# A change to a kernel

A Trainium2 kernel in raw Bass. Each change is traced through the code before it is run; then its result is given, and at the end why.

## The inputs

From the reference program:

~~~python
D_MODEL = 1024
BATCH = 1
SEQ = 256
DEPTH = 2
CTX_LEN = 256
GRID_W = 64
N_MIXERS = 2
N_LAYERS_A = (DEPTH + 1) // 2
N_LAYERS_B = DEPTH // 2
BRANCH_WIDTH = D_MODEL
DA_HEAD_DIM = 64
DA_HEADS = BRANCH_WIDTH // (2 * DA_HEAD_DIM)
DA_QK_WIDTH = DA_HEADS * 2 * DA_HEAD_DIM
DA_IN_WIDTH = 2 * DA_QK_WIDTH + 2 * BRANCH_WIDTH
GQ_HEAD_DIM = 128
GQ_HEADS = BRANCH_WIDTH // GQ_HEAD_DIM
GQ_KV_HEADS = 2
GQ_Q_WIDTH = GQ_HEADS * GQ_HEAD_DIM
GQ_KV_WIDTH = GQ_KV_HEADS * GQ_HEAD_DIM
GQ_IN_WIDTH = GQ_Q_WIDTH + 2 * GQ_KV_WIDTH + BRANCH_WIDTH
ROPE_THETA = 10000.0
Q_BLOCK = 128
NORM_EPS = 1e-6
DEPTH_2 = 1
CHUNK = 64
HEAD_DIM = 64
MIX_WIDTH = D_MODEL
A_WIDTH = MIX_WIDTH // 2
B_WIDTH = MIX_WIDTH - A_WIDTH
A_HEADS = A_WIDTH // HEAD_DIM
B_HEADS = B_WIDTH // HEAD_DIM
KV_LATENT = 128
IDX_HEADS = 4
IDX_DIM = 32
TOPK_MAX = 256
NUM_BUCKETS = 32
MAX_DISTANCE = 128
ROPE_BASE = 10000.0
RMS_EPS = 1e-6
GN_EPS = 1e-5
IN_WIDTH = sum(IN_SIZES)
_drawn_inputs = setup_inputs
def setup_inputs(seed=0):
    out = dict(first_inputs(seed))
    for name, value in second_inputs(seed + 1).items():
        if name != "x":
            out[name + "_2"] = value
    return out
def setup_inputs(seed=0):
    import zlib
    import numpy as np
    out = dict(_drawn_inputs(seed))
    spreads = {}
    factors = {'b_qk_g': 3.729,
     'q_norm_w_2': 8.0,
     'k_norm_w_2': 8.0,
     'kv_norm_w_2': 8.0,
     'rel_bias_2': 14.674,
     'ret_gn_w_2': 103.063,
     'ret_gn_b_2': 93.225,
     'norm2_w_2': 13.773}
    for name, (base, spread) in spreads.items():
        noise = np.random.default_rng([zlib.crc32(name.encode()), seed]).standard_normal(out[name].shape)
        drawn = base * np.exp(spread * noise) if base else spread * noise
        out[name] = __import__('jax').numpy.asarray(drawn.astype(out[name].dtype))
    for name, factor in factors.items():
        out[name] = (out[name] * factor).astype(out[name].dtype)
    return out
~~~

## The kernel

This version passes the check below. Parts that the changes do not touch are left out, as marked.

~~~python
import math
from contextlib import ExitStack
import concourse.bass as bass
from concourse import mybir
F32 = mybir.dt.float32
F32R = mybir.dt.float32r
ALU = mybir.AluOpType
ACTF = mybir.ActivationFunctionType
AX_X = mybir.AxisListType.X
P = 128
D = 1024
KT = D // P
XT = 2
NT = 4
COLS = 512
HALF_KT = 4
# ... lines 17 to 28 left out
class Sequence:
    def __init__(self, moved):
        self.moved, self.count, self.last = moved, {}, None
    def note(self, ins, sem):
        self.count[sem.name] = self.count.get(sem.name, 0) + 1
        self.last = (sem, self.count[sem.name])
    def freed(self, ins, name):
        self.last = self.moved(name)
def halves_plan():
    plan = []
    for stage, chunks in (("ada0", 4), ("in0", 8), ("ada0g", 2), ("ada1", 6), ("out0", 2), ("in1", 5), ("out1", 2),
                          ("in2", 6), ("out2", 2)):
# ... lines 41 to 51 left out
    if stage in ("in0", "out0") or (stage, chunk) == ("in1", 2):
# ... lines 53 to 59 left out
def banks_plan():
    order = {b: [] for b in range(8)}
    place = {}
    def put(name, bank):
        place[name] = (bank, len(order[bank]))
# ... lines 65 to 73 left out
    def norm(stage):
        for k in range(KT):
            put((stage, k), 2 + k % 4)
# ... lines 77 to 93 left out
    for stage, c, t, part in BESIDE_ATTENTION0:
# ... lines 95 to 151 left out
def block_kernel(nc, a, out):
    halves = halves_plan()
    half_no = {key: g for g, key in enumerate(halves)}
    place = banks_plan()
    ctx = ExitStack()
    with ctx:
        def sb(name, shape, dt=F32):
            return ctx.enter_context(nc.sbuf_tensor(name, shape, dt))
        def sem(name):
            return ctx.enter_context(nc.semaphore(name))
        xs = sb("xs", [P, NT, D])
        with ExitStack() as parts:
            act_hi = parts.enter_context(nc.sbuf_tensor("act_hi", [P, KT, NT * P], F32R))
            act_lo = parts.enter_context(nc.sbuf_tensor("act_lo", [P, KT, NT * P], F32R))
# ... lines 166 to 174 left out
        gate0 = sb("gate0", [P, 2, D])
        sc = sb("sc", [P, 8, COLS])
        ident = sb("ident", [P, P])
        vecs = sb("vecs", [P, P])
        cols = sb("cols", [P, P])
# ... lines 180 to 184 left out
        mod = sb("mod", [P, 2, 2, KT, 2])
        zero = sb("zero", [P, 1])
# ... lines 187 to 196 left out
        ss = sb("ss", [P, 256])
# ... lines 198 to 203 left out
        gate1 = kT[:].rearrange("p h n -> p (h n)")[:, 3 * D:4 * D]
        mrow = qT[:].rearrange("p h n -> p (h n)")[:, 0:3 * D]
        xn = zbuf
        y_tok = vbuf
# ... lines 208 to 235 left out
        psum = ctx.enter_context(nc.psum_tensor("psum", [P, 8, COLS], F32))
        toep_dram = nc.dram_tensor("toep_scratch", (HEADS, COLS), F32, kind="Internal").ap()
        landed = [sem(f"raw_landed{i}") for i in range(RING)]
        s_whi, s_wlo, s_wused = sem("w_hi_ready"), sem("w_lo_ready"), sem("w_first_half_used")
        full = [sem(f"bank{b}_full") for b in range(8)]
        free = [sem(f"bank{b}_free") for b in range(8)]
        s_v, s_a, s_g = sem("vector_seq"), sem("scalar_seq"), sem("pool_seq")
        s_cin, s_xin, s_par, s_par1, s_par2 = sem("consts_in"), sem("x_in"), sem("params_in"), sem("ada1_params_in"), sem("block2_in")
        s_cst = sem("cstat_ready")
        s_mod = sem("mod_rows_ready")
        s_silu = sem("silu_exp")
        s_silu_v = sem("silu_cols")
        s_xn, s_h, s_act = sem("xn_ready"), sem("act_hi_ready"), sem("act_ready")
        s_rot, s_attn = sem("rot_ready"), sem("attn_in_ready")
        s_mx, s_ex, s_comb, s_pt = sem("max_ready"), sem("exp_ready"), sem("probs_ready"), sem("probsT_ready")
        s_tanh, s_sq = sem("tanh_ready"), sem("square_sum_ready")
        s_powin, s_powout = sem("mean_ready"), sem("rstd_ready")
        s_tok = sem("gated_ready")
        s_rinv = sem("rinv_ready")
        s_lamin, s_lamout = sem("lambda_sums"), sem("lambda_exps")
        s_toep, s_toepw, s_toepr, s_idx = sem("toep_ready"), sem("toep_written"), sem("toep_read"), sem("idx_relu_ready")
        s_store = sem("stored")
# ... lines 258 to 263 stand in the diff
        N_PAR = 13
        mrow1 = act_lo_f32[:, 0:3 * D]
        mrow0g = gate0[:, 0, :]
        k_flat = kT[:].rearrange("p h n -> p (h n)")
        ss_norm = {("norm0", t): t for t in range(NT)}
        ss_norm.update({("norm1", t): 4 + t for t in range(NT)})
        ss_norm.update({("norm2", t): 8 + t for t in range(XT)})
        ss_norm.update({("norm3", t): 10 + t for t in range(XT)})
# ... lines 272 to 274 left out
        def half_src(stage, c, h):
            rows = slice(h * HALF_KT * P, (h + 1) * HALF_KT * P)
# ... lines 277 to 305 left out
        for g, (stage, c, h) in enumerate(halves):
# ... lines 307 to 317 left out
        for g, (stage, c, h) in enumerate(halves):
            n_landed[g % RING] += 32 if stage == "gu" else 16
            landed_at[g] = n_landed[g % RING]
        act_base, n = {}, 0
        for stage, count in (("norm0", 8), ("turn_o0", 8), ("norm1", 8), ("turn_o1", 4), ("norm2", 8),
                             ("turn_o2", 4), ("norm3", 8), ("hidden", 2 * FFN_STEPS)):
# ... lines 324 to 326 left out
        norm_tiles = {"norm0": NT, "norm1": NT, "norm2": XT, "norm3": XT}
# ... lines 328 to 348 left out
        def bank(name, n=COLS):
# ... lines 350 to 352 left out
        def _(sp):
# ... lines 354 to 376 left out
            for g in range(RING, len(halves)):
# ... lines 378 to 383 left out
                if halves[g] == ("in2", 2, 0):
                    sp.wait_ge(s_xn, xn_base["norm2"] + XT)
# ... lines 386 to 397 left out
            for t in range(XT):
                sp.wait_ge(s_outr, 2 * (t + 1))
                sp.dma_start(out[0, t * P:(t + 1) * P, :], xs[:, t, :]).then_inc(s_store, 16)
# ... lines 401 to 403 left out
        def bank_free(name):
            return free[place[name][0]]
        def finished(name):
            b, n = place[name]
            return full[b], n + 1
        def moved(name):
            b, n = place[name]
            return free[b], n + 1
        def tile_cols(t, n=1):
            return slice(t * P, (t + n) * P)
        def last_unit(stage):
            c = GEMM_CHUNKS[stage] - 1
            return (stage, c, gemm_tiles(stage, c)[-1])
        NORM_COLS = {"norm2": C_N1, "norm3": C_N2}
        h_base, n = {}, 0
        for stage, count in (("norm0", 8), ("turn_o0", 8), ("norm1", 8), ("turn_o1", 4), ("norm2", 8),
# ... lines 420 to 426 stand in the diff
        before_act = {"norm0": None, "turn_o0": "in0", "norm1": "out0", "turn_o1": "in1", "norm2": "out1",
                      "turn_o2": "in2", "norm3": "out2"}
        rot_units = ([("turn0", c, t) for c in range(4) for t in range(NT)]
                     + [("turn1", c, t) for c in range(3) for t in gemm_tiles("in1", c)]
                     + [("turn_qa", t) for t in range(XT)] + [("turn_qb", t) for t in range(XT)]
                     + [("turn_kb", t) for t in range(XT)])
# ... lines 433 to 435 left out
        z_first0, z_first1 = half_no[("in0", 6, 0)], half_no[("in1", 3, 0)]
        sq_order = ([("norm0", t) for t in range(NT)] + [("sub", t) for t in range(NT)]
                    + [("norm1", t) for t in range(NT)]
                    + [("qk1", c, t) for c in range(3) for t in gemm_tiles("in1", c)]
                    + [("norm2", t) for t in range(XT)] + [("qa", t) for t in range(XT)]
                    + [("lat", t) for t in range(XT)] + [("ka", t) for t in range(XT)]
                    + [("gn", t) for t in range(XT)] + [("norm3", t) for t in range(XT)])
        sq_no = {name: n for n, name in enumerate(sq_order)}
        @block.tensor
        def _(pe):
# ... lines 446 to 449 left out
                return psum[:, b, :]
            def act_ready(stage, c, t, k):
                src = act_of[stage]
                if c:
                    return
# ... lines 455 to 460 stand in the diff
                name = (stage, c, t)
                o = begin(name) if parts[0] == 0 else psum[:, place[name][0], :]
                g0 = half_no[(stage, c, 0)]
                n = half_width(g0)
                for h in parts:
                    pe.wait_ge(s_wlo, g0 + h + 1)
                    hi, lo = w_view(w_hi, g0 + h), w_view(w_lo, g0 + h)
                    for kk in range(HALF_KT):
                        k = h * HALF_KT + kk
                        act_ready(stage, c, t, k)
                        x_hi, x_lo = act_hi[:, k, tile_cols(t)], act_lo[:, k, tile_cols(t)]
                        pe.matmul(o[:, 0:n], x_hi, hi[:, kk, :], start=(k == 0), stop=False)
                        pe.matmul(o[:, 0:n], x_hi, lo[:, kk, :], start=False, stop=False)
                        mm = pe.matmul(o[:, 0:n], x_lo, hi[:, kk, :], start=False, stop=(k == KT - 1))
# ... lines 475 to 508 left out
            def norm(stage):
                for t in range(norm_tiles[stage]):
                    pe.wait_ge(s_xn, xn_base[stage] + t + 1)
                for k in range(KT):
                    o = begin((stage, k))
                    for t in range(norm_tiles[stage]):
                        mm = pe.transpose(o[:, tile_cols(t)], xn[:, t, k * P:(k + 1) * P], ident[:])
                    mm.then_inc(bank_full((stage, k)), 1)
# ... lines 517 to 766 left out
        def _(act):
            seq = Sequence(moved)
            done_halves = [0]
            def split_through(g):
                while done_halves[0] <= min(g, len(halves) - 1):
                    n = done_halves[0]
                    act.wait_ge(landed[n % RING], landed_at[n])
                    if n >= RING:
                        act.wait_ge(*released[n - RING])
                    seq.note(act.activation(w_hi[:, n % RING, 0:half_size(n)], raw[:, n % RING, 0:half_size(n)],
                                             ACTF.Copy).then_inc(s_whi, 1), s_whi)
                    done_halves[0] += 1
            def run_chunk(stage, c, unit, before_norm=False):
# ... lines 780 to 786 stand in the diff
                    split_through(g0 + 4)
            def square_sum(name, src, dst_junk, accum=None):
                act.wait_ge(*seq.last)
                if accum is None:
                    ins = act.activation(dst_junk, src, ACTF.Square)
                else:
# ... lines 793 to 823 stand in the diff
                    for h in range(2):
                        act.wait_ge(*finished((stage, t, h)))
                        ps = psum[:, place[(stage, t, h)][0], :].rearrange("p (k n) -> p k n", k=HALF_KT)
                        seq.note(act.activation(act_hi[:, h * HALF_KT:(h + 1) * HALF_KT, tile_cols(t)], ps,
                                                 ACTF.Copy).then_inc(s_h, 1), s_h)
            def move(dst, name, n=COLS, scale=1.0, wait_for=None):
# ... lines 830 to 832 left out
                src = psum[:, place[name][0], 0:n]
                if len(dst.shape) == 3:
                    src = src.rearrange("p (k n) -> p k n", k=dst.shape[1])
                seq.freed(act.activation(dst, src, ACTF.Copy, scale=scale).then_inc(bank_free(name), 1), name)
            def tanh_half(dst, name, n=COLS):
                act.wait_ge(*finished(name))
                seq.note(act.activation(dst, psum[:, place[name][0], 0:n], ACTF.Tanh, scale=0.5).then_inc(s_tanh, 1), s_tanh)
            act.wait_ge(s_cin, 16 * N_CIN)
            seq.note(act.activation(silu_t[:, 1, :], silu_t[:, 0, :], ACTF.Tanh, scale=0.5).then_inc(s_silu, 1), s_silu)
            for t in range(XT):
                act.dma_start(xs[:, t, :], a["x"][0, t * P:(t + 1) * P, :]).then_inc(s_xin, 16)
                act.dma_start(xs[:, XT + t, :], a["ctx"][0, t * P:(t + 1) * P, :]).then_inc(s_xin, 16)
            split_through(2)
            act.wait_ge(s_xin, 16 * NT)
            for t in range(NT):
                square_sum(("norm0", t), xs[:, t, :], sc[:, 2 * (t % 2):2 * (t % 2) + 2, :].rearrange("p a n -> p (a n)"),
                           ss[:, t:t + 1])
            for c in range(4):
                run_chunk("ada0", c, lambda c, t: move(mrow[:, c * COLS:(c + 1) * COLS], ("ada0", c, 0)))
# ... lines 852 to 858 stand in the diff
                dst = (qT if c < 2 else kT)[:, 4 * (c % 2):4 * (c % 2) + 4, tile_cols(t)]
                move(dst, name, scale=0.125 if c < 2 else 1.0)
            def unit0(c, t):
                n = c * NT + t
                if 2 <= n < 2 + len(turned):
                    move_turned(turned[n - 2])
                if c in (4, 5):
                    move(vbuf[:, t, (c - 4) * COLS:(c - 3) * COLS], ("in0", c, t))
            for c in range(6):
                run_chunk("in0", c, unit0)
            def exp0(p):
# ... lines 870 to 874 left out
                for s in range(2):
                    b = place[("s0", p, s)][0]
                    seq.freed(act.activation(sc[:, 2 * (p % 2) + s, 0:n], psum[:, b, 0:n], ACTF.Exp,
                                                 bias=nmax[:, p % 2, s:s + 1], accum_out=rsum[:, p % 2, s:s + 1]).then_inc(bank_free(("s0", p, s)), 1), ("s0", p, s))
# ... lines 879 to 895 left out
            for p in range(NT * HEADS):
# ... lines 897 to 904 left out
                if p in SPLITS_BESIDE0:
                    split_through(done_halves[0])
                if p in SUB_AT:
                    sub_squares(SUB_AT.index(p))
            out0(NT * HEADS - 1)
            beside0(NT * HEADS - 1)
            sub_squares(NT - 1)
            act.wait_ge(s_powin, pow_at[("sub", NT - 2)][0] + 1)
            to_feature("turn_o0", range(NT - 1))
            def out_unit(stage, c, t):
# ... lines 915 to 924 stand in the diff
                    to_feature("turn_o0", range(NT - 1, NT))
            def norm_square(stage, t, base):
                act.wait_ge(s_res, base + t + 1)
                square_sum((stage, t), xs[:, t, :],
                           sc[:, 2 * (t % 2):2 * (t % 2) + 2, :].rearrange("p a n -> p (a n)"),
                           ss[:, ss_norm[(stage, t)]:ss_norm[(stage, t)] + 1])
            run_chunk("out0", 0, unit_out0)
            def unit_last0(c, t):
                out_unit("out0", c, t)
                if t >= 2:
# ... lines 935 to 943 stand in the diff
            def move_turned1(name):
                _, c, t = name
                if c < 2:
                    move(qT[:, 4 * c:4 * c + 4, tile_cols(t)], name, scale=float(P) ** -0.5)
                else:
                    move(kT[:, 0:2, tile_cols(t)], name, n=256)
            def unit1(c, t):
# ... lines 951 to 955 left out
                ps = psum[:, place[name][0], :]
                if n >= 2:
                    act.wait_ge(s_powin, pow_at[("qk1", *units1[n - 2])][0] + 1)
                if c == 2:
                    seq.note(act.activation(vbuf[:, t, 0:256], ps[:, 256:512], ACTF.Copy).then_inc(s_a, 1), s_a)
# ... lines 961 to 966 left out
            def exp1(p):
# ... lines 968 to 971 left out
                seq.freed(act.activation(sc[:, p % 2, :], psum[:, b, :], ACTF.Exp, bias=nmax[:, p % 2, 0:1],
                                             accum_out=rsum[:, p % 2, 0:1]).then_inc(bank_free(("s1", p)), 1), ("s1", p))
            exp1(0)
            z_units1 = [(c, t) for c in (3, 4) for t in range(XT)]
            for p in range(XT * HEADS):
# ... lines 977 to 981 left out
                if p % 4 == 3:
                    c, t = z_units1[p // 4]
                    tanh_half(zbuf[:, t, (c - 3) * COLS:(c - 2) * COLS], ("in1", c, t))
                if p == 6:
                    split_through(z_first1 + 3)
                if p == 8:
                    split_through(z_first1 + 4)
            split_through(half_no[("out1", 0, 0)] + 2)
# ... lines 990 to 997 stand in the diff
                name = ("in2", c, t)
                ps = psum[:, place[name][0], :]
                if c == 0:
                    act.wait_ge(*finished(name))
                    square_sum(("qa", t), ps, sc[:, 5 + t, :])
                elif c == 1:
                    act.wait_ge(*finished(name))
                    seq.note(act.activation(iq[:, t, :], ps[:, 128:256], ACTF.Copy).then_inc(s_a, 1), s_a)
                    seq.note(act.activation(ik4[:, t, :].rearrange("p (r d) -> p r d", r=4),
                                             ps[:, 256:288].unsqueeze(1).broadcast_to((P, 4, 32)), ACTF.Copy).then_inc(s_a, 1), s_a)
                    seq.note(act.activation(iw[:, t, :], ps[:, 288:292], ACTF.Copy, scale=0.5).then_inc(s_a, 1), s_a)
                    square_sum(("lat", t), ps[:, 0:P], z_flat[:, 0:P], ss[:, ss_lat + t:ss_lat + t + 1])
                elif c == 2:
                    move(qaT[:, :, tile_cols(t)], ("turn_qa", t), scale=0.125)
                elif c == 3:
                    for u in range(XT if t == 0 else 0):
# ... lines 1014 to 1016 left out
                        seq.note(act.activation(cT[:, tile_cols(u)], tp[:, 0:P], ACTF.Copy,
                                                 scale=cols[:, C_KV:C_KV + 1]).then_inc(s_a, 1), s_a)
                        seq.note(act.activation(iqT[:, tile_cols(u)], tp[:, P:2 * P], ACTF.Copy).then_inc(s_a, 1), s_a)
                        seq.freed(act.activation(ikT[:, tile_cols(u)], tp[:, 2 * P:3 * P], ACTF.Copy).then_inc(bank_free(nm), 1), nm)
# ... lines 1021 to 1041 left out
            for p in range(8):
                act.wait_ge(s_mx, (NT + XT) * HEADS + p + 1)
                for e in range(2):
                    v = sc[:, p % 2, 256 * e:256 * e + 256]
                    seq.note(act.activation(v, v, ACTF.Exp, bias=nmax[:, p % 2, e:e + 1],
                                             accum_out=rsum[:, p % 2, e:e + 1]).then_inc(s_ex if e else s_a, 1), s_ex if e else s_a)
# ... lines 1048 to 1064 left out
            def hidden_hi(j):
                for t in range(XT):
# ... lines 1067 to 1069 left out
                    ps = psum[:, 6 + t, 0:256].rearrange("p (k n) -> p k n", k=2)
# ... lines 1071 to 1082 left out
        def _(pool):
# ... lines 1084 to 1086 left out
            for dst, src in ((sel[:], a["k_sel"]), (rope_a[:], a["k_rope_a"]),
# ... lines 1088 to 1096 left out
                pool.dma_start(dst, src).then_inc(s_par, 16)
# ... lines 1098 to 1106 left out
            for t in range(NT):
                pool.wait_ge(*moved(("in0", 6, t)))
                pool.wait_ge(*moved(("in0", 7, t)))
                z = zbuf[:, t, :].rearrange("p (h d) -> p h d", d=P)
                seq.note(pool.tensor_tensor(z, z, subln[:].unsqueeze(1).broadcast_to((P, HEADS, P)), ALU.mult).then_inc(s_zg, 1), s_zg)
            for t in range(NT):
# ... lines 1113 to 1116 left out
                seq.note(pool.tensor_tensor(o, o, rstd[:, n:n + HEADS].unsqueeze(2).broadcast_to((P, HEADS, P)), ALU.mult).then_inc(s_og, 1), s_og)
            powers_through(("norm3", XT - 1))
        @block.vector
        def _(dve):
            seq = Sequence(moved)
            done_halves = [0]
            def split_through(g):
                while done_halves[0] <= min(g, len(halves) - 1):
                    n = done_halves[0]
                    r = slice(0, half_size(n))
                    dve.wait_ge(s_whi, n + 1)
                    seq.note(dve.tensor_tensor(w_lo[:, n % RING, r], raw[:, n % RING, r],
                                                w_hi[:, n % RING, r].bitcast(F32), ALU.subtract).then_inc(s_wlo, 1), s_wlo)
                    done_halves[0] += 1
            def run_chunk(stage, c, unit, before_norm=False):
# ... lines 1132 to 1138 stand in the diff
                    split_through(g0 + 4)
            def free_bank(name):
                dve.wait_ge(*seq.last)
                seq.freed(dve.tensor_copy(ss[0:1, 255:256], psum[0:1, place[name][0], 0:1]).then_inc(bank_free(name), 1), name)
            def mean_power(key, sums, width, scale, eps=EPS):
                i, n, w = pow_at[key]
                assert i == seq.count.get(s_powin.name, 0) and w == width, key
                seq.note(dve.tensor_scalar(ms[:, n:n + w], sums, scale, eps, ALU.mult, ALU.add).then_inc(s_powin, 1), s_powin)
            def rs(key):
                i, n, w = pow_at[key]
                dve.wait_ge(s_powout, i + 1)
                return rstd[:, n:n + w]
            def squares(name):
                dve.wait_ge(s_sq, sq_no[name] + 1)
            def norm_in(stage):
                tiles = norm_tiles[stage]
                for t in range(tiles):
                    squares((stage, t))
                    n0 = ss_norm[(stage, t)]
                    mean_power((stage, t), ss[:, n0:n0 + 1], 1, 1.0 / D)
# ... lines 1159 to 1173 stand in the diff
                    for h in range(2):
                        name = (stage, t, h)
                        dve.wait_ge(s_h, h_base[stage] + 2 * t + h + 1)
                        ps = psum[:, place[name][0], :].rearrange("p (k n) -> p k n", k=HALF_KT)
                        r = slice(h * HALF_KT, (h + 1) * HALF_KT)
                        seq.freed(dve.tensor_tensor(act_lo[:, r, tile_cols(t)], ps,
                                                        act_hi[:, r, tile_cols(t)].bitcast(F32), ALU.subtract).then_inc(bank_free(name), 1), name)
            def rope(src, table, heads, half, dst, src_name=None, on_done=None):
# ... lines 1182 to 1186 left out
                x, ta, tb, o = v(src), v(sc[:, 3, :]), v(sc[:, 4, :]), v(dst)
                dve.wait_ge(*seq.last)
                seq.note(dve.tensor_tensor(ta, x, full_cos, ALU.mult).then_inc(s_v, 1), s_v)
                seq.note(dve.tensor_tensor(tb[:, :, 0, :], x[:, :, 1, :], one_sin, ALU.mult).then_inc(s_v, 1), s_v)
                ins = dve.tensor_tensor(tb[:, :, 1, :], x[:, :, 0, :], one_sin, ALU.mult)
                if src_name:
                    seq.freed(ins.then_inc(bank_free(src_name), 1), src_name)
                else:
                    seq.note(ins.then_inc(s_v, 1), s_v)
                dve.wait_ge(*seq.last)
                seq.note(dve.tensor_tensor(o[:, :, 0, :], ta[:, :, 0, :], tb[:, :, 0, :], ALU.subtract).then_inc(s_v, 1), s_v)
                seq.note(dve.tensor_tensor(o[:, :, 1, :], ta[:, :, 1, :], tb[:, :, 1, :], ALU.add).then_inc(s_rot, 1), s_rot)
# ... lines 1199 to 1204 left out
            seq.note(dve.scalar_tensor_tensor(out=silu_t[:, 1, :], in0=silu_t[:, 1, :], scalar=1.0,
                                               in1=silu_t[:, 0, :], op0=ALU.add, op1=ALU.mult).then_inc(s_v, 1), s_v)
# ... lines 1207 to 1209 left out
            seq.freed(dve.tensor_copy(cols[:, 0:N_COLS], psum[:, place[("cols",)][0], 0:N_COLS]).then_inc(bank_free(("cols",)), 1), ("cols",))
            dve.wait_ge(*seq.last)
            seq.note(dve.tensor_copy(c_hi[:], cols[:, 0:16]).then_inc(s_v, 1), s_v)
            dve.wait_ge(*seq.last)
            seq.note(dve.tensor_tensor(c_lo[:], cols[:, 0:16], c_hi[:].bitcast(F32), ALU.subtract).then_inc(s_v, 1), s_v)
            dve.wait_ge(*seq.last)
            for g in range(4):
                src = (c_hi[:].bitcast(F32) if g < 2 else c_lo[:])[:, 8 * (g % 2):8 * (g % 2) + 8]
                seq.note(dve.tensor_copy(cstat[:, :, 32 * g:32 * g + 32], src.unsqueeze(2).broadcast_to((P, KT, 32))).then_inc(s_cst if g == 3 else s_v, 1), s_cst if g == 3 else s_v)
# ... lines 1219 to 1223 left out
            seq.note(dve.tensor_tensor(prod, pairs[:, :, 0, :], pairs[:, :, 1, :], ALU.mult).then_inc(s_v, 1), s_v)
            dve.wait_ge(*seq.last)
            seq.note(dve.tensor_reduce(lam_s[:, 0:2], prod, AX_X, ALU.add).then_inc(s_lamin, 1), s_lamin)
            def mod_sums(l):
                nm = (f"mod{l}",)
                dve.wait_ge(*finished(nm))
                ps = psum[:, place[nm][0], 0:32].rearrange("p (w k s) -> p w k s", w=2, k=KT)
                b = cols[:, C_ADAB + 24 * l:C_ADAB + 24 * l + 16].rearrange("p (w k) -> p w k", w=2)
                for w in range(2):
                    ins = dve.tensor_tensor(mod[:, l, 1 - w], ps[:, w], b[:, w].unsqueeze(2).broadcast_to((P, KT, 2)), ALU.add)
                    if w:
                        seq.freed(ins.then_inc(bank_free(nm), 1), nm)
                    else:
                        seq.note(ins.then_inc(s_v, 1), s_v)
                dve.wait_ge(*seq.last)
                g = cols[:, C_PRE + 8 * l:C_PRE + 8 * l + 8].unsqueeze(2).broadcast_to((P, KT, 2))
                seq.note(dve.scalar_tensor_tensor(out=mod[:, l, 0], in0=mod[:, l, 0], scalar=1.0, in1=g,
                                                   op0=ALU.add, op1=ALU.mult).then_inc(s_mod, 1), s_mod)
            for c in range(4):
                run_chunk("ada0", c, lambda c, t: None)
            mod_sums(0)
            dve.wait_ge(s_lamout, 1)
# ... lines 1246 to 1252 stand in the diff
                    dve.wait_ge(*finished(name))
                    ps = psum[:, place[name][0], :]
                    rot_free(("turn0", c, t))
                    if t < XT:
                        rope(ps, (rope_a[:, 0, t, :], rope_a[:, 1, t, :]), 8, 32, rot_buf(("turn0", c, t)), name)
                    else:
                        seq.note(dve.tensor_copy(rot_buf(("turn0", c, t)), ps).then_inc(s_rot, 1), s_rot)
# ... lines 1260 to 1268 left out
            def comb0(p):
                n = NT * P if p < XT * HEADS else XT * P
                dve.wait_ge(*moved(("s0", p, 0)))
                dve.wait_ge(*moved(("s0", p, 1)))
                r = rinv[:, p % 2, :]
                if p >= 2:
                    dve.wait_ge(*moved(("pv0", p - 2)))
                seq.note(dve.reciprocal(r[:, 0:2], rsum[:, p % 2, :]).then_inc(s_v, 1), s_v)
                dve.wait_ge(*seq.last)
                seq.note(dve.scalar_tensor_tensor(out=r[:, 2:3], in0=r[:, 1:2], scalar=neg_lambda,
                                                   in1=rsum[:, p % 2, 0:1], op0=ALU.mult, op1=ALU.mult).then_inc(s_v, 1), s_v)
# ... lines 1280 to 1282 left out
                seq.note(dve.scalar_tensor_tensor(out=sc[:, 4 + p % 2, 0:n], in0=sc[:, 2 * (p % 2) + 1, 0:n],
                                                   scalar=r[:, 2:3], in1=sc[:, 2 * (p % 2), 0:n],
                                                   op0=ALU.mult, op1=ALU.add).then_inc(s_comb, 1), s_comb)
# ... lines 1286 to 1291 left out
            def sub_mean(t):
                squares(("sub", t))
                n0 = 32 + 8 * t
                src = squares0[:, t] if t < NT - 1 else sc[:, 0:2, :].rearrange("p a (h d) -> p (a h) d", d=P)
# ... lines 1296 to 1322 left out
            dve.wait_ge(*finished(("gate1", 0, 1)))
# ... lines 1324 to 1326 left out
            for c in range(2):
                nm = ("gate1", 0, c)
                r = slice(c * COLS, (c + 1) * COLS)
                seq.freed(dve.tensor_tensor(gate1[:, r], psum[:, place[nm][0], :], k_flat[:, r], ALU.add).then_inc(bank_free(nm), 1), nm)
                dve.wait_ge(*seq.last)
                seq.note(dve.tensor_tensor(gate1[:, r], gate1[:, r], k_flat[:, D + c * COLS:D + (c + 1) * COLS], ALU.mult).then_inc(s_v, 1), s_v)
            def gates0():
                for c in range(2):
                    r = slice(c * COLS, (c + 1) * COLS)
                    dve.wait_ge(*finished(("gate0", 0, c)))
                    dve.wait_ge(*finished(("gate0", 1, c)))
                    for s in range(2):
                        nm = ("gate0", s, c)
                        seq.freed(dve.tensor_tensor(sc[:, 2 * c + s, :], psum[:, place[nm][0], :], k_flat[:, 2 * D + c * COLS:2 * D + (c + 1) * COLS],
                                                    ALU.add).then_inc(bank_free(nm), 1), nm)
                    for s in range(2):
                        dve.wait_ge(*seq.last)
# ... lines 1344 to 1360 stand in the diff
                mean_power((stage, t), ss[:, n0:n0 + 1], 1, 1.0 / D)
            def normed(stage, t):
                seq.note(dve.tensor_scalar(xn[:, t, :], xs[:, t, :], rs((stage, t)), None, ALU.mult).then_inc(s_xn, 1), s_xn)
            def residual_steps(l, tiles, t):
                stage = f"norm{l + 1}"
                if 1 <= t <= tiles:
# ... lines 1367 to 1369 left out
                if t < tiles:
# ... lines 1371 to 1375 left out
                    to_feature("turn_o0", range(NT - 1, NT))
                if c == 1 and t == 0:
                    gates0()
                if c == 1:
                    residual_steps(0, NT, t)
            run_chunk("out0", 0, unit_out0)
# ... lines 1382 to 1388 stand in the diff
            def unit1(c, t):
                n, w = unit_no[(c, t)], 4 if c < 2 else 2
                name = ("in1", c, t)
                key = ("qk1", c, t)
                squares(key)
                n0 = 80 + 4 * n
                dve.wait_ge(*seq.last)
                seq.note(dve.tensor_reduce(ss[:, n0:n0 + w], sc[:, 5 + n % 2, 0:w * P].rearrange("p (h d) -> p h d", d=P),
                                            AX_X, ALU.add).then_inc(s_v, 1), s_v)
                dve.wait_ge(*seq.last)
                mean_power(key, ss[:, n0:n0 + w], w, 1.0 / P)
                ps = psum[:, place[name][0], 0:w * P].rearrange("p (h d) -> p h d", d=P)
                buf = sc[:, 7, 0:w * P].rearrange("p (h d) -> p h d", d=P)
                seq.freed(dve.tensor_tensor(buf, ps, rs(key).unsqueeze(2).broadcast_to((P, w, P)), ALU.mult).then_inc(bank_free(name), 1), name)
# ... lines 1403 to 1406 left out
                if t < XT:
                    seq.note(dve.tensor_tensor(buf, buf, g, ALU.mult).then_inc(s_v, 1), s_v)
                    rope(sc[:, 7, :], (rope_b[:, 0, t, :], rope_b[:, 1, t, :]), w, 64, rot_buf(nm))
                else:
                    dst = rot_buf(nm)[:, 0:w * P].rearrange("p (h d) -> p h d", d=P)
                    seq.note(dve.tensor_tensor(dst, buf, g, ALU.mult).then_inc(s_rot, 1), s_rot)
            for c in range(3):
                run_chunk("in1", c, unit1)
            def max1(p):
                dve.wait_ge(*finished(("s1", p)))
                b = place[("s1", p)][0]
                if p >= 2:
                    dve.wait_ge(*moved(("s1", p - 2)))
                seq.note(dve.tensor_reduce(nmax[:, p % 2, 0:1], psum[:, b, :], AX_X, ALU.max, negate=True).then_inc(s_mx, 1), s_mx)
            def out1(p):
                t, h = divmod(p, HEADS)
                dve.wait_ge(*finished(("pv1", p)))
                seq.freed(dve.tensor_scalar(qT[:, h, tile_cols(t)], psum[:, 7, 0:P], rinv[:, p % 2, 0:1], None,
                                                ALU.mult).then_inc(bank_free(("pv1", p)), 1), ("pv1", p))
# ... lines 1426 to 1428 left out
            for p in range(XT * HEADS):
                if p + 1 < XT * HEADS:
                    max1(p + 1)
                dve.wait_ge(*moved(("s1", p)))
# ... lines 1433 to 1436 left out
                if p % 4 == 3:
                    c, t = z_units1[p // 4]
                    gate_z(zbuf[:, t, (c - 3) * COLS:(c - 2) * COLS], ("in1", c, t))
                if p == 6:
                    split_through(z_first1 + 3)
                if p == 8:
                    split_through(z_first1 + 4)
            out1(XT * HEADS - 1)
            dve.wait_ge(*seq.last)
            for t in range(XT):
                z = zbuf[:, t, :].rearrange("p (h d) -> p h d", d=P)
                seq.note(dve.scalar_tensor_tensor(out=z, in0=qT[:, :, tile_cols(t)], scalar=0.5, in1=z,
                                                   op0=ALU.mult, op1=ALU.mult).then_inc(s_tok, 1), s_tok)
            split_through(half_no[("out1", 0, 0)] + 2)
            to_feature("turn_o1", XT)
            run_chunk("out1", 0, lambda c, t: None)
# ... lines 1453 to 1458 stand in the diff
                name = ("in2", c, t)
                ps = psum[:, place[name][0], :]
                if c == 0:
                    squares(("qa", t))
                    n0 = 120 + 8 * t
                    seq.note(dve.tensor_reduce(ss[:, n0:n0 + 8], sc[:, 5 + t, :].rearrange("p (h d) -> p h d", d=64),
                                                AX_X, ALU.add).then_inc(s_v, 1), s_v)
                    dve.wait_ge(*seq.last)
                    mean_power(("qa", t), ss[:, n0:n0 + 8], 8, 1.0 / 64)
                    buf = sc[:, 7, :].rearrange("p (h d) -> p h d", d=64)
                    v = ps.rearrange("p (h d) -> p h d", d=64)
                    dve.wait_ge(*seq.last)
                    seq.freed(dve.tensor_tensor(buf, v, rs(("qa", t)).unsqueeze(2).broadcast_to((P, 8, 64)), ALU.mult).then_inc(bank_free(name), 1), name)
# ... lines 1472 to 1474 left out
                    seq.note(dve.tensor_tensor(rot_buf(nm).rearrange("p (h d) -> p h d", d=64), buf,
                                                qkn2[:, 0, :].unsqueeze(1).broadcast_to((P, 8, 64)), ALU.mult).then_inc(s_rot, 1), s_rot)
                elif c == 1:
                    squares(("lat", t))
                    mean_power(("lat", t), ss[:, ss_lat + t:ss_lat + t + 1], 1, 1.0 / P)
                    seq.freed(dve.tensor_scalar(lat[:, t, :], ps[:, 0:P], rs(("lat", t)), None, ALU.mult).then_inc(bank_free(name), 1), name)
                elif c in (2, 3):
# ... lines 1482 to 1485 left out
                    if c == 3 and t == 0:
                        dve.wait_ge(*finished(("bias",)))
                        seq.note(dve.tensor_copy(toep, psum[0:HEADS, place[("bias",)][0], :]).then_inc(s_toep, 1), s_toep)
# ... lines 1489 to 1530 left out
            for h in range(HEADS):
# ... lines 1532 to 1535 left out
                ps = psum[:, place[nm][0], :]
# ... lines 1537 to 1539 left out
            for t in range(XT):
# ... lines 1541 to 1544 left out
                n0 = 140 + 16 * t
# ... lines 1546 to 1551 left out
            for t in range(XT):
                squares(("gn", t))
                n0 = 140 + 16 * t + 8
# ... lines 1555 to 1569 left out
            def max2(p):
                t, hp = divmod(p, 4)
                buf = sc[:, p % 2, :]
# ... lines 1573 to 1586 left out
            def out2(p):
# ... lines 1588 to 1592 left out
                ps = psum[:, 7, 0:P].rearrange("p (e d) -> p e d", e=2)
                dst = mix[:, t, hp * P:(hp + 1) * P].rearrange("p (e d) -> p e d", e=2)
                ins = dve.tensor_tensor(dst, ps, rinv[:, p % 2, 0:2].unsqueeze(2).broadcast_to((P, 2, 64)), ALU.mult)
# ... lines 1596 to 1627 left out
            def hidden_lo(j):
                for t in range(XT):
                    dve.wait_ge(s_h, h_base["hidden"] + 2 * j + t + 1)
                    ps = psum[:, 6 + t, 0:256].rearrange("p (k n) -> p k n", k=2)
# ... lines 1632 to 1649 left out
def _constants():
# ... lines 1651 to 1659 left out
    rows, cols = tok // 64, tok % 64
# ... lines 1661 to 1685 left out
def kernel(**inputs):
# ... lines 1687 to 1695 left out
    for key, v in arrays.items():
        args[key[3:]] = nc.dram_tensor(key, v.shape, mybir.dt.from_np(v.dtype), kind="ExternalInput").ap()
# ... lines 1698 to 1701 left out
~~~

## The check

Each version is built for the chip and then run in the instruction-level simulator with its race detector on. The run must end, and the outputs must be finite and agree with the reference within bounds. A version can fail by a data race, a semaphore race, a deadlock, NaN or inf, wrong values, a read of memory that it has not written, or a refusal by the build. The simulator fills memory that was never written with NaN and refuses most reads of bytes that still belong to an earlier tile.

## Change 1, to the kernel above

~~~diff
--- before.py
+++ after.py
@@ -258,6 +258,7 @@
         s_outr = sem("out_ready")
         s_yc = sem("centred")
         s_half = sem("minus_half")
+        s_modx, s_psq = sem("x_modulated"), sem("product_square_sum_ready")
         s_zg, s_og = sem("gate_branch_weighted"), sem("head_outputs_normed")
         s_res, s_yret = sem("residual_ready"), sem("retention_head_done")
         N_CIN = 8
@@ -420,7 +421,7 @@
                              ("turn_o2", 4), ("norm3", 8), ("hidden", 2 * FFN_STEPS)):
             h_base[stage] = n
             n += count
-        act_base = {"norm0": 0, "norm1": 8, "norm2": 16, "norm3": 24}
+        act_base = {"norm0": 0, "norm1": 8}
         act_of = {"in0": "norm0", "out0": "turn_o0", "in1": "norm1", "out1": "turn_o1", "in2": "norm2",
                   "out2": "turn_o2", "gu": "norm3"}
         tok_base = {"turn_o0": 0, "turn_o1": NT, "turn_o2": NT + XT}
@@ -455,6 +456,9 @@
                 if src in act_base:
                     if t == 0:
                         pe.wait_ge(s_act, act_base[src] + k + 1)
+                elif src in NORM_COLS:
+                    if t == 0:
+                        pe.wait_ge(*moved((src, k)))
                 elif k % HALF_KT == 0:
                     pe.wait_ge(*moved((src, t, k // HALF_KT)))
             def gemm_unit(stage, c, t, parts=(0, 1)):
@@ -780,7 +784,7 @@
                 g0 = half_no[(stage, c, 0)]
                 tiles = gemm_tiles(stage, c)
                 for t in tiles:
-                    if t == tiles[-1]:
+                    if t == tiles[-1] and not before_norm:
                         split_through(g0 + 3)
                     unit(c, t)
                 if not before_norm:
@@ -793,31 +797,27 @@
                     ins = act.activation(dst_junk, src, ACTF.Square, accum_out=accum)
                 assert seq.count.get(s_sq.name, 0) == sq_no[name], name
                 seq.note(ins.then_inc(s_sq, 1), s_sq)
-            def norm(stage, l=None):
-                tiles = norm_tiles[stage]
+            def norm_modulated(stage, l):
+                for k in range(KT + 1):
+                    if k < KT:
+                        act.wait_ge(*finished((stage, k)))
+                        if k >= 2:
+                            act.wait_ge(s_act, act_base[stage] + k - 1)
+                        r = slice(0, XT * P)
+                        seq.note(act.activation(sc[:, 5 + k % 2, r], psum[:, place[(stage, k)][0], r], ACTF.Identity,
+                                                scale=mod[:, l, 0, k, 0:1], bias=mod[:, l, 1, k, 0:1]).then_inc(s_modx, 1), s_modx)
+                    if k == 1 and before_act[stage]:
+                        act.wait_ge(*finished(last_unit(before_act[stage])))
+                    if k >= 1:
+                        act.wait_ge(*moved((stage, k - 1)))
+                        seq.note(act.activation(act_hi[:, k - 1, :], sc[:, 5 + (k - 1) % 2, :], ACTF.Copy).then_inc(s_h, 1), s_h)
+            def norm(stage):
+                act.wait_ge(*finished(last_unit(before_act[stage])))
+                c0, r = NORM_COLS[stage], slice(0, XT * P)
                 for k in range(KT):
                     act.wait_ge(*finished((stage, k)))
-                    buf = sc[:, 5 + k % 2, :]
-                    if k >= 2:
-                        act.wait_ge(s_act, act_base[stage] + k - 1)
-                    ps = psum[:, place[(stage, k)][0], :]
-                    for s in range(tiles // XT):
-                        r = slice(s * XT * P, (s + 1) * XT * P)
-                        if l is None:
-                            c0 = NORM_COLS[stage]
-                            ins = act.activation(buf[:, r], ps[:, r], ACTF.Identity, scale=cols[:, c0 + k:c0 + k + 1],
-                                                 bias=zero[:])
-                        else:
-                            ins = act.activation(buf[:, r], ps[:, r], ACTF.Identity, scale=mod[:, l, 0, k, s:s + 1],
-                                                 bias=mod[:, l, 1, k, s:s + 1])
-                        if s == tiles // XT - 1:
-                            seq.freed(ins.then_inc(bank_free((stage, k)), 1), (stage, k))
-                        else:
-                            seq.note(ins.then_inc(s_a, 1), s_a)
-                    act.wait_ge(*seq.last)
-                    if k == 0 and before_act[stage]:
-                        act.wait_ge(*finished(last_unit(before_act[stage])))
-                    seq.note(act.activation(act_hi[:, k, 0:tiles * P], buf[:, 0:tiles * P], ACTF.Copy).then_inc(s_h, 1), s_h)
+                    seq.note(act.activation(act_hi[:, k, r], psum[:, place[(stage, k)][0], r], ACTF.Identity,
+                                            scale=cols[:, c0 + k:c0 + k + 1], bias=zero[:]).then_inc(s_h, 1), s_h)
             def to_feature(stage, tiles):
                 act.wait_ge(*finished(last_unit(before_act[stage])))
                 for t in (range(tiles) if isinstance(tiles, int) else tiles):
@@ -852,7 +852,7 @@
             act.wait_ge(s_lamin, 1)
             seq.note(act.activation(lam_s[:, 2:4], lam_s[:, 0:2], ACTF.Exp).then_inc(s_lamout, 1), s_lamout)
             act.wait_ge(s_mod, 1)
-            norm("norm0", 0)
+            norm_modulated("norm0", 0)
             turned = [("turn0", c, t) for c in range(4) for t in range(NT)]
             def move_turned(name):
                 _, c, t = name
@@ -915,10 +915,15 @@
                 name = (stage, c, t)
                 act.wait_ge(*finished(name))
                 ps = psum[:, place[name][0], :]
-                seq.note(act.activation(y_tok[:, t, c * COLS:(c + 1) * COLS], ps, ACTF.Copy).then_inc(s_a, 1), s_a)
+                if c == 0:
+                    seq.note(act.activation(y_tok[:, t, 0:COLS], ps, ACTF.Copy).then_inc(s_a, 1), s_a)
                 act.wait_ge(*seq.last)
                 n0 = ss_post[(stage, t)]
-                seq.freed(act.activation(sc[:, 7, :], ps, ACTF.Square, accum_out=ss[:, n0 + c:n0 + c + 1]).then_inc(bank_free(name), 1), name)
+                ins = act.activation(sc[:, 7, :], ps, ACTF.Square, accum_out=ss[:, n0 + c:n0 + c + 1])
+                if c == 0:
+                    seq.freed(ins.then_inc(bank_free(name), 1), name)
+                else:
+                    seq.note(ins.then_inc(s_psq, 1), s_psq)
             def unit_out0(c, t):
                 out_unit("out0", c, t)
                 if c == 0 and t == NT - 2:
@@ -935,9 +940,10 @@
                     norm_square("norm1", t - 2, 0)
             run_chunk("out0", 1, unit_last0, before_norm=True)
             norm_square("norm1", NT - 2, 0)
+            split_through(half_no[("in1", 0, 0)] + 1)
             norm_square("norm1", NT - 1, 0)
             act.wait_ge(s_mod, 2)
-            norm("norm1", 1)
+            norm_modulated("norm1", 1)
             split_through(half_no[("in1", 0, 0)] + 2)
             units1 = [(c, t) for c in range(3) for t in gemm_tiles("in1", c)]
             unit_no = {u: n for n, u in enumerate(units1)}
@@ -990,8 +996,9 @@
             to_feature("turn_o1", XT)
             for c in range(2):
                 run_chunk("out1", c, lambda c, t: out_unit("out1", c, t), before_norm=(c == 1))
-            for t in range(XT):
-                norm_square("norm2", t, NT)
+            norm_square("norm2", 0, NT)
+            split_through(half_no[("in2", 0, 0)] + 1)
+            norm_square("norm2", 1, NT)
             norm("norm2")
             split_through(half_no[("in2", 0, 0)] + 2)
             def unit2(c, t):
@@ -1132,7 +1139,7 @@
                 g0 = half_no[(stage, c, 0)]
                 tiles = gemm_tiles(stage, c)
                 for t in tiles:
-                    if t == tiles[-1]:
+                    if t == tiles[-1] and not before_norm:
                         split_through(g0 + 3)
                     unit(c, t)
                 if not before_norm:
@@ -1159,15 +1166,24 @@
                 for t in range(tiles):
                     assert seq.count.get(s_xn.name, 0) == xn_base[stage] + t
                     seq.note(dve.tensor_scalar(xn[:, t, :], xs[:, t, :], rs((stage, t)), None, ALU.mult).then_inc(s_xn, 1), s_xn)
+            def norm_lo_modulated(stage, l):
+                for k in range(KT + 1):
+                    if k < KT:
+                        dve.wait_ge(s_modx, act_base[stage] + k + 1)
+                        r = slice(XT * P, NT * P)
+                        seq.freed(dve.tensor_scalar(sc[:, 5 + k % 2, r], psum[:, place[(stage, k)][0], r], mod[:, l, 0, k, 1:2],
+                                                    mod[:, l, 1, k, 1:2], ALU.mult, ALU.add).then_inc(bank_free((stage, k)), 1), (stage, k))
+                    if k >= 1:
+                        dve.wait_ge(s_h, h_base[stage] + k)
+                        seq.note(dve.tensor_tensor(act_lo[:, k - 1, :], sc[:, 5 + (k - 1) % 2, :], act_hi[:, k - 1, :].bitcast(F32),
+                                                    ALU.subtract).then_inc(s_act, 1), s_act)
             def norm_lo(stage):
-                tiles = norm_tiles[stage]
-                if before_act[stage]:
-                    dve.wait_ge(*finished(last_unit(before_act[stage])))
+                c0, r = NORM_COLS[stage], slice(0, XT * P)
                 for k in range(KT):
                     dve.wait_ge(s_h, h_base[stage] + k + 1)
-                    r = slice(0, tiles * P)
-                    seq.note(dve.tensor_tensor(act_lo[:, k, r], sc[:, 5 + k % 2, r], act_hi[:, k, r].bitcast(F32),
-                                                ALU.subtract).then_inc(s_act, 1), s_act)
+                    seq.freed(dve.scalar_tensor_tensor(out=act_lo[:, k, r], in0=psum[:, place[(stage, k)][0], r],
+                                                       scalar=cols[:, c0 + k:c0 + k + 1], in1=act_hi[:, k, r].bitcast(F32),
+                                                       op0=ALU.mult, op1=ALU.subtract).then_inc(bank_free((stage, k)), 1), (stage, k))
             def to_feature(stage, tiles):
                 dve.wait_ge(*finished(last_unit(before_act[stage])))
                 for t in (range(tiles) if isinstance(tiles, int) else tiles):
@@ -1246,7 +1262,7 @@
             neg_lambda = lam_s[:, 4:5]
             seq.note(dve.tensor_scalar(neg_lambda, lam_s[:, 3:4], LAMBDA_INIT, lam_s[:, 2:3], ALU.subtract,
                                         ALU.subtract).then_inc(s_v, 1), s_v)
-            norm_lo("norm0")
+            norm_lo_modulated("norm0", 0)
             def unit0(c, t):
                 name = ("in0", c, t)
                 if c < 4:
@@ -1344,17 +1360,20 @@
                         seq.note(dve.tensor_tensor(gate0[:, s, r], sc[:, 2 * c + s, :], gate0[:, 1, r], ALU.mult).then_inc(s_v, 1), s_v)
             def post_mean(l, t):
                 stage = f"out{l}"
+                gate = gate1 if l else gate0[:, t // XT, :]
                 dve.wait_ge(*moved((stage, 0, t)))
-                dve.wait_ge(*moved((stage, 1, t)))
+                seq.note(dve.tensor_tensor(y_tok[:, t, 0:COLS], y_tok[:, t, 0:COLS], gate[:, 0:COLS], ALU.mult).then_inc(s_v, 1), s_v)
+                name = (stage, 1, t)
+                dve.wait_ge(*finished(name))
+                seq.note(dve.tensor_tensor(y_tok[:, t, COLS:D], psum[:, place[name][0], :], gate[:, COLS:D], ALU.mult).then_inc(s_v, 1), s_v)
+                dve.wait_ge(s_psq, l * NT + t + 1)
                 n0 = ss_post[(stage, t)]
-                seq.note(dve.tensor_tensor(ss[:, n0:n0 + 1], ss[:, n0:n0 + 1], ss[:, n0 + 1:n0 + 2], ALU.add).then_inc(s_v, 1), s_v)
+                seq.freed(dve.tensor_tensor(ss[:, n0:n0 + 1], ss[:, n0:n0 + 1], ss[:, n0 + 1:n0 + 2], ALU.add).then_inc(bank_free(name), 1), name)
                 dve.wait_ge(*seq.last)
                 mean_power((f"post{l}", t), ss[:, n0:n0 + 1], 1, 1.0 / D)
             def residual(l, t):
-                seq.note(dve.scalar_tensor_tensor(out=y_tok[:, t, :], in0=y_tok[:, t, :], scalar=rs((f"post{l}", t)),
-                                                   in1=gate1 if l else gate0[:, t // XT, :], op0=ALU.mult, op1=ALU.mult).then_inc(s_v, 1), s_v)
-                dve.wait_ge(*seq.last)
-                seq.note(dve.tensor_tensor(xs[:, t, :], xs[:, t, :], y_tok[:, t, :], ALU.add).then_inc(s_res, 1), s_res)
+                seq.note(dve.scalar_tensor_tensor(out=xs[:, t, :], in0=y_tok[:, t, :], scalar=rs((f"post{l}", t)),
+                                                   in1=xs[:, t, :], op0=ALU.mult, op1=ALU.add).then_inc(s_res, 1), s_res)
             def norm_mean(stage, t):
                 squares((stage, t))
                 n0 = ss_norm[(stage, t)]
@@ -1382,7 +1401,8 @@
             run_chunk("out0", 1, unit_out0, before_norm=True)
             residual_steps(0, NT, NT)
             residual_steps(0, NT, NT + 1)
-            norm_lo("norm1")
+            split_through(half_no[("in1", 0, 0)] + 1)
+            norm_lo_modulated("norm1", 1)
             split_through(half_no[("in1", 0, 0)] + 2)
             units1 = [(c, t) for c in range(3) for t in gemm_tiles("in1", c)]
             unit_no = {u: n for n, u in enumerate(units1)}
@@ -1453,6 +1473,7 @@
             run_chunk("out1", 1, lambda c, t: residual_steps(1, XT, t), before_norm=True)
             residual_steps(1, XT, XT)
             residual_steps(1, XT, XT + 1)
+            split_through(half_no[("in2", 0, 0)] + 1)
             norm_lo("norm2")
             split_through(half_no[("in2", 0, 0)] + 2)
             def unit2(c, t):
~~~

### Trace

1. The diff, hunk by hunk.
- `s_modx`, `s_psq`: two new semaphores.
- `act_base` keeps only norm0 and norm1; `act_ready` gets a branch on `NORM_COLS` that waits `moved((src, k))`.
- ACT and DVE `run_chunk`: the last-tile `split_through(g0 + 3)` is skipped when `before_norm`.
- ACT `norm` becomes `norm_modulated` (norm0, norm1; `sc` rows 5 and 6, `s_modx`, `s_h`) and a shorter `norm` (norm2, norm3; PSUM straight to `act_hi`).
- ACT `out_unit`: for c = 1 there is no copy to `y_tok`, and the Square increments `s_psq` instead of freeing the bank.
- ACT norm1 and norm2: `split_through(... + 1)` sits between the norm squares.
- DVE `norm_lo_modulated` and a new `norm_lo`.
- DVE `post_mean`, `residual`: the gate is applied early, chunk 1 is read straight from PSUM, and `xs` is updated by one instruction.
- DVE: `split_through(... + 1)` before norm1 and norm2.

2. `act_base` and `s_act`. Norm0 adds 8 and norm1 adds 8, so norm1's base of 8 holds. Norm2 and norm3 no longer increment `s_act`, and `act_ready` no longer looks them up. PE waits `free[b] >= n + 1`, which the DVE `norm_lo` instruction raises as it finishes `act_lo`. That instruction followed `s_h`, so `act_hi` is written too. The wait is made for c = 0, t = 0; later tiles follow on the in-order PE. Apart from ACT's wait in `norm_modulated`, other uses of `s_act` would be in omitted lines; none is printed.

3. `norm_modulated`, first trips for norm1.
- ACT k=0: `finished((norm1,0))`, writes `sc[5]` columns 0:256, `s_modx` 9.
- DVE k=0: waits `s_modx >= 9`, reads the same bank's columns 256:512, writes the other half of `sc[5]`, frees the bank.
- ACT k=1: fills half of `sc[6]`, waits out0's last unit, waits `moved((norm1,0))`, copies `sc[5]` to `act_hi[:,0]`. DVE's free followed `s_modx`, so ACT's own write is complete as well.
- DVE k=1: fills the other half of `sc[6]`, waits `s_h`, subtracts into `act_lo[:,0]`, `s_act` 9.
Is `sc[5]` overwritten early at k=2? ACT waits `s_act >= 8 + 2 - 1 = 9`, so both readers of trip 0 are done; DVE's write waits `s_modx` 11, which lies after that. Closed.

4. Middle and last trips. At k=5 ACT waits `s_act >= 12`, the subtract of k=3, which used the same row. At k=8 ACT waits `moved((norm1,7))` and copies; DVE waits `h_base + 8` and subtracts. Each wait is met by an instruction issued earlier on the other engine, so no cycle. Norm0 has the same loop with base 0 and no earlier matmul reader. Bank k+4 is written by PE only after DVE frees bank k. The later `sc[5 + n % 2]` Square of `unit1` follows in1's matmul, which needed all eight `s_act`. Closed.

5. New operands. `tensor_scalar` has one PSUM input and two fp32 `[P, 1]` scalars of one dtype. `scalar_tensor_tensor` in `norm_lo` has one PSUM tensor, with `act_hi` in SBUF. The Trainium skill's PSUM page allows one PSUM tensor input per VectorE instruction. `act_lo` becomes product minus rounded product, which matches the intended split because `zero` is added. Norm2 also orders ACT's bank read before DVE's by `s_h`.

6. Splits. After out0 chunk 0, `split_through(g0 + 4)` has already covered both halves of chunk 1 and in1's first half. The only later one, in1's second half, moves behind `norm_square("norm1", NT - 2, 0)` on ACT and behind the last residual step on DVE. ACT's split waits for the landed weights and a PE release; DVE's waits `s_whi`. PE's remaining out0 tiles do not need that half. The exact `released` entries are omitted. No printed wait closes a cycle; the in2 case has the same form.

7. `s_psq` counts. Out0 raises it to 1..4, out1 to 5 and 6. DVE waits `l * NT + t + 1`, that is 1..4 and 5, 6. ACT t=2 then waits `s_res >= 1` from `residual(0, 0)`; the printed counts agree, the body of `residual_steps` being partly omitted.

8. Data in `post_mean`. `y_tok[:, t, 0:512]` is written by ACT's copy, and `moved((stage,0,t))` comes from the Square that waited for that copy. Is `gate0` complete? `gates0()` is called before `residual_steps(0, NT, t)` at c = 1, t = 0. Its waits before later multiplies cover every part except the final `gate0[:, 1, 512:1024]`, which is read only from t = 2, after further DVE waits. `gate1` is written well before. The two sums in `ss` are covered by `moved` and `s_psq`. `residual` reads `y_tok` after `dve.wait_ge(*seq.last)` on a later DVE instruction, and writes `xs` in place at matching elements. Values close.

9. The bank of `("out0", 1, t)`. ACT executes
`act.wait_ge(*finished(name))`, then `act.activation(sc[:, 7, :], ps, ACTF.Square, ...)` with `s_psq`.
DVE executes
`dve.wait_ge(*finished(name))`, then `tensor_tensor(y_tok[:, t, COLS:D], psum[:, place[name][0], :], ...)`, and only afterwards `dve.wait_ge(s_psq, l * NT + t + 1)`.
Does anything order these two reads? Both start from the same `full[b]` value. For t = 0 DVE's earlier wait is on chunk 0, long finished; ACT's `seq.last` is its own. `s_psq` lies behind DVE's read, and ACT waits for no DVE increment between. So ScalarE and VectorE may stream all 512 columns of one bank, on all partitions, at once. The same holds for t = 1 and for out1.

10. Is a pair of reads harmless? The Trainium skill's page on PSUM says it is not: any two engines in one bank and quadrant at once collide, ScalarE read against VectorE read included, and readers can get wrong data. Before the change ACT made both reads and DVE touched only `y_tok`, so this pair is new. Elsewhere in the diff such pairs are ordered by `s_modx` and `s_h`. What remains uncertain is whether the race detector counts two reads.

11. Bank release. The ss add frees the bank after `s_psq` and behind the DVE multiply on a FIFO engine, so PE's next write is behind both readers.

12. Weighing. Counts, buffers, operands and waits close. The one access left open is the pair of reads in `post_mean` and `out_unit`, met first at out0 chunk 1, tile 0. Both engines are released by the same increment, so an overlap is likely on ordinary schedules. The forecast is a PSUM bank conflict reported as a data race; a pass remains possible if only pairs with a write are counted.

Verdict before the run: it fails with a data race (chance of passing: 45 in 100).

### Result

The version failed with a data race.

~~~text
PsumBankConflict: PSUM bank conflict (core 0): Activation READ(psum) and the earlier DVE READ(psum) both use PSUM bank 0, partitions 0-31, and nothing orders them: the earlier instruction is DVE instruction #313 and engine Activation is only synchronized with DVE instructions through #305.
Prior Instruction I-7124 : DVE TensorTensor wait:S[bank0_full]>=25 out=[dt.float32@vbuf_set+512:[[4096, 128], [1, 512]]] in=[dt.float32@psum_set:[[4096, 128], [1, 512]], dt.float32@gate0_set+512:[[2048, 128], [1, 512]]] op=AluOpType.mult  update:S[vector_seq]++1
Current Instruction I-5519 : ACT Activation wait:S[w_hi_ready]>=45 out=[dt.float32@sc_set+3584:[[4096, 128], [1, 512]], dt.float32@ss_set+13:[[256, 128], [1, 1]]] in=[dt.float32@psum_set:[[4096, 128], [1, 512]], 0, 1, 0] func=ActivationFunctionType.Square  update:S[product_square_sum_ready]++1
~~~

## Trying a fix

Step 9 found it: DVE #313 is the `y_tok[:, t, COLS:D]` multiply behind `bank0_full` 25, and Activation's `Square` is synchronized with DVE only through #305. Waiting on `s_psq` before the multiply orders both reads, for out0 and out1; ACT need not wait for DVE.

~~~diff
--- before.py
+++ after.py
@@ -1366,6 +1366,6 @@
                 name = (stage, 1, t)
                 dve.wait_ge(*finished(name))
+                dve.wait_ge(s_psq, l * NT + t + 1)
                 seq.note(dve.tensor_tensor(y_tok[:, t, COLS:D], psum[:, place[name][0], :], gate[:, COLS:D], ALU.mult).then_inc(s_v, 1), s_v)
-                dve.wait_ge(s_psq, l * NT + t + 1)
                 n0 = ss_post[(stage, t)]
                 seq.freed(dve.tensor_tensor(ss[:, n0:n0 + 1], ss[:, n0:n0 + 1], ss[:, n0 + 1:n0 + 2], ALU.add).then_inc(bank_free(name), 1), name)
~~~

`s_psq` rises when the Square completes, so the DVE read follows the ACT read in both layers. Counts stay 1 to 4 and 5 to 6. DVE already waited there for the same value, and the multiply moved behind it signals only `s_v`, so no new cycle arises. The bank is still freed after both reads. The risk is a later fault in norm1, norm2 or the left-out lines that the first failure hid; it looks smaller than the chance of a pass. Chance of passing: 80 in 100.

The patched version passed the check.

The pass confirms that both reads of the bank are now ordered, in out0 and out1, and that no second fault stopped this check; the patched version was not run on a chip. The patch cures the fault. It gives up the overlap of the Square and the chunk 1 multiply on the same tile, and keeps the rest of the change. The `finished(name)` wait in `post_mean` is now redundant. No other printed place needs the mend.

## Why change 1 failed

The rule stands in the Trainium skill's PSUM page: two engines may not use one bank and quadrant unordered, even to read. It measured a hardware error and wrong data for that pairing, so overlapping reads would be harmful on a chip too. Before the change DVE waited `moved((stage, 1, t))`, the Square's own increment, before using `y_tok`, and left the bank to ACT.

The trace in hindsight. Step 9 decided it and step 10 supplied the rule. The result settles the doubt left in steps 10 and 12: the checker does count two reads. Step 4 is false as worded in "Bank k+4 is written by PE only after DVE frees bank k": the printed plan is `put((stage, k), 2 + k % 4)`, so trips k and k+4 share one bank among 2 to 5. Steps 4 (the later Square of `unit1`), 6 (`released`) and 7 (`residual_steps`) leaned in part on left-out lines; the patched version keeps that code and passes in the simulator. The trace named no second fault.

To carry over. When a change makes a second engine read or write a PSUM bank that another engine also uses, check that the two accesses are ordered against each other, by a semaphore wait or a chain of waits, unless they lie in different 32-partition quadrants. Two reads count as well; both waiting for the producer's matmul orders neither against the other.
